# A change to a kernel

A Trainium2 kernel in raw Bass. Each change is traced through the code before it is run; then its result is given, and at the end why.

## The inputs

From the reference program:

~~~python
D_MODEL = 1024
BATCH = 1
SEQ = 512
DEPTH = 2
EPS = 1e-6
ROPE_THETA = 10000.0
NEG = -1e30
TINY = 1e-30
Q_BLOCK = 128
NSA_HEADS = 8
NSA_KV_GROUPS = 2
NSA_HEAD_DIM = 64
CMP_BLOCK = 32
CMP_STRIDE = 16
CMP_HIDDEN = 4 * NSA_HEAD_DIM
SLC_BLOCK = 64
SLC_TOPK = 16
N_LOCAL_FORCED = 2
FORCE_BONUS = 1e4
SLC_Q_BLOCK = 64
WINDOW = 512
MLA_HEADS = 8
MLA_Q_LORA = 256
MLA_KV_LORA = 128
MLA_NOPE = 64
MLA_ROPE = 32
MLA_V = 64
D_FF = 4 * D_MODEL
NSA_Q_COLS = NSA_HEADS * NSA_HEAD_DIM
NSA_KV_COLS = 2 * NSA_KV_GROUPS * NSA_HEAD_DIM
NSA_GATE_COLS = 3 * NSA_HEADS
IN_SPLITS = (NSA_Q_COLS, NSA_KV_COLS, NSA_KV_COLS, NSA_KV_COLS, NSA_GATE_COLS,
             MLA_Q_LORA, MLA_KV_LORA, MLA_ROPE, D_MODEL, D_MODEL)
IN_COLS = sum(IN_SPLITS)
kernel_name = 'hybrid_nsa_mla_gated_block'
_gather_bg = jax.vmap(jax.vmap(lambda t, i: t[i]))
_drawn_inputs = setup_inputs
def setup_inputs(seed: int = 0) -> dict:
    key = jax.random.key(seed)
    ks = jax.random.split(key, 20)
    L = DEPTH
    hd = NSA_HEAD_DIM
    def nrm(k, shape, scale):
        return jax.random.normal(k, shape, jnp.float32) * scale
    def gain(k, shape):
        return 1.0 + nrm(k, shape, 0.02)
    return {
        'x': nrm(ks[0], (BATCH, SEQ, D_MODEL), 1.0),
        'attn_norm': gain(ks[1], (L, D_MODEL)),
        'w_in': nrm(ks[2], (L, D_MODEL, IN_COLS), D_MODEL ** -0.5),
        'cmp_pe': nrm(ks[3], (L, 2, CMP_BLOCK, hd), 0.1),
        'cmp_w1': nrm(ks[4], (L, 2, CMP_BLOCK * hd, CMP_HIDDEN), (CMP_BLOCK * hd) ** -0.5),
        'cmp_w2': nrm(ks[5], (L, 2, CMP_HIDDEN, hd), CMP_HIDDEN ** -0.5),
        'nsa_w_o': nrm(ks[6], (L, NSA_Q_COLS, D_MODEL), NSA_Q_COLS ** -0.5),
        'mla_q_norm': gain(ks[7], (L, MLA_Q_LORA)),
        'mla_kv_norm': gain(ks[8], (L, MLA_KV_LORA)),
        'mla_w_uq': nrm(ks[9], (L, MLA_Q_LORA, MLA_HEADS * (MLA_NOPE + MLA_ROPE)), MLA_Q_LORA ** -0.5),
        'mla_w_ukv': nrm(ks[10], (L, MLA_KV_LORA, MLA_HEADS * (MLA_NOPE + MLA_V)), MLA_KV_LORA ** -0.5),
        'mla_w_o': nrm(ks[11], (L, MLA_HEADS * MLA_V, D_MODEL), (MLA_HEADS * MLA_V) ** -0.5),
        'w_out': nrm(ks[12], (L, D_MODEL, D_MODEL), D_MODEL ** -0.5),
        'mlp_norm': gain(ks[13], (L, D_MODEL)),
        'w_up': nrm(ks[14], (L, D_MODEL, D_FF), D_MODEL ** -0.5),
        'w_down': nrm(ks[15], (L, D_FF, D_MODEL), D_FF ** -0.5),
        'final_norm': gain(ks[16], (D_MODEL,)),
    }
def setup_inputs(seed=0):
    import zlib
    import numpy as np
    out = dict(_drawn_inputs(seed))
    spreads = {}
    factors = {'attn_norm': 8.0,
     'cmp_pe': 2.711,
     'mla_q_norm': 8.0,
     'mla_kv_norm': 8.0,
     'final_norm': 2.846}
    for name, (base, spread) in spreads.items():
        noise = np.random.default_rng([zlib.crc32(name.encode()), seed]).standard_normal(out[name].shape)
        drawn = base * np.exp(spread * noise) if base else spread * noise
        out[name] = jnp.asarray(drawn.astype(out[name].dtype))
    for name, factor in factors.items():
        out[name] = (out[name] * factor).astype(out[name].dtype)
    return out
~~~

## The kernel

This version passes the check below. Parts that the changes do not touch are left out, as marked.

~~~python
from contextlib import ExitStack
import concourse.bass as bass
from concourse import mybir
F32 = mybir.dt.float32
R32 = mybir.dt.float32r
BF16 = mybir.dt.bfloat16
ACT = mybir.ActivationFunctionType
ALU = mybir.AluOpType
AX = mybir.AxisListType
P = 128
L = 2
S = 512
D = 1024
KT = D // P
QT = S // P
HD = 64
HEADS = 8
PAIRS = HEADS // 2
N_CMP = 31
NC = 32
EPS = 1e-6
TINY = 1e-30
# ... lines 23 to 32 stand in the diff
U_OUT = U_WO + KT
U_MLP = U_OUT + KT
QUARTERS = 4
U_QUARTER = 2 * KT
NU = U_MLP + QUARTERS * U_QUARTER
TILE = {item: g for g, item in enumerate(p for p in PREFIX if p[0] in ("Q", "GATE", "KS", "KW", "KC", "VC", "MISC", "CQ"))}
G_MLA = len(TILE)
G_OUT = G_MLA + 4 * PAIRS
G_MLP = G_OUT + KT
NG = G_MLP + QUARTERS * U_QUARTER
ROPED = [("Q", 0), ("Q", 1), ("Q", 2), ("Q", 3), ("KS", 0), ("KW", 0), ("KC", 0)]
NGATE = 2 * KT
WUSED0 = 2
GFREE0 = KT + 2
PR_ATTN, PR_MLP, PR_QN, PR_KVN, PR_PE, NPAR = 0, 8, 16, 18, 19, 51
# ... lines 48 to 66 left out
class Chain:
# ... lines 68 to 72 left out
    def mark(self, ins):
        ins.then_inc(self.sem, 1)
        self.n += 1
    def wait(self):
        self.eng.wait_ge(self.sem, self.n)
def build(nc, units, params, x_in, tables, cf32, cmasks, gates_dram, out):
    ctx = ExitStack()
    with ctx:
        def sb(name, shape, dt):
            return ctx.enter_context(nc.sbuf_tensor(name, shape, dt))
# ... lines 83 to 89 left out
        xg = sb("xg", [P, 2, KT, S], R32)
        area = sb("area", [P, AREA], R32)
        area_b = sb("area_b", [P, 2 * 2 * PT_LEN], R32)
        pcT = sb("pcT", [P, 2, 2, S], R32)
        cn = sb("cn", [P, 2, 3, S], R32)
        vblk = sb("vblk", [P, 2, 4, P], R32)
        F = sb("F", [P, 8, S], F32)
        Y = sb("Y", [P, 2, S], F32)
        rs = sb("rs", [P, S], F32)
        kpe = sb("kpe", [P, S], F32)
        rope = sb("rope", [P, 3, S], F32)
        constf = sb("constf", [P, 2, P], F32)
        constb = sb("constb", [P, 3, P], BF16)
# ... lines 103 to 108 stand in the diff
        nmx = sb("nmx", [P, 4], F32)
        sums = sb("sums", [P, 4], F32)
        rsum = sb("rsum", [P, 4], F32)
        QS = area[:, 0:4096].rearrange("p (h n) -> p h n", h=HEADS)
        KN = area[:, 4096:8192].rearrange("p (g b c n) -> p b g c n", b=2, g=2, c=2)
# ... lines 114 to 117 left out
        H = area[:, 0:8192].rearrange("p (c m n) -> p c m n", c=2, m=KT)
# ... lines 119 to 123 left out
        ident, mask01 = constf[:, 0, :], constf[:, 1, :].rearrange("p (q n) -> p q n", q=QT)
# ... lines 125 to 127 left out
        G = [bank("G0"), bank("G1")]
        SB = [bank("S0"), bank("S1")]
        TP = [bank("T0"), bank("T1")]
        O = [bank("O0"), bank("O1")]
# ... lines 132 to 153 left out
        s_whi, s_wlo = sems("s_whi", "s_wlo")
        s_wused = sem("s_wused")
        s_gfree = sem("s_gfree")
        s_par = sem("s_par")
        s_sq, s_sqadd = sems("s_sq", "s_sqadd")
        s_ms, s_rms, s_rs = sems("s_ms", "s_rms", "s_rs")
        s_xhi, s_xlo = sems("s_xhi", "s_xlo")
# ... lines 161 to 164 left out
        s_tgT, s_tg, s_gt = sems("s_tgT", "s_tg", "s_gt")
        s_pe1, s_swap, s_kpe = sems("s_pe1", "s_swap", "s_kpe")
        s_csq, s_csum, s_cms, s_crms = sems("s_csq", "s_csum", "s_cms", "s_crms")
# ... lines 168 to 173 left out
        s_cs, s_cmax, s_cexp, s_cw = sems("s_cs", "s_cmax", "s_cexp", "s_cw")
# ... lines 175 to 181 left out
        s_hsq, s_hhi, s_hlo = sems("s_hsq", "s_hhi", "s_hlo")
# ... lines 183 to 203 left out
        def _(pool):
# ... lines 205 to 212 left out
            with pool.Fori(0, L) as l:
# ... lines 214 to 220 left out
                for item in PREFIX:
# ... lines 222 to 235 left out
                    if item[0] == "GATE":
# ... lines 237 to 239 left out
                        pool.dma_start(gates_dram[i], Y[:, 1, :]).then_inc(s_gst, 16)
# ... lines 241 to 251 left out
                for j, (t, e, br, qt) in enumerate(JOBS):
# ... lines 253 to 256 left out
                    pool.tensor_scalar(p, p, rsum[:, j % 4:j % 4 + 1], gt[:, qt, col:col + 1] if gated else None,
                                       ALU.mult, ALU.mult if gated else ALU.bypass).then_inc(s_scl, 1)
# ... lines 259 to 267 left out
                with pool.Fori(0, QUARTERS) as f:
                    for m in range(KT):
                        pool.wait_ge(s_gfree, l * NG + f * U_QUARTER + (G_MLP + m + 1 + GFREE0))
                        if m >= 2:
                            pool.wait_ge(s_hlo, l * (QUARTERS * KT) + f * KT + (m - 1))
                        pool.tensor_tensor(F[:, m % 2, :], Y[:, m % 2, :], Y[:, m % 2, :], ALU.mult)\
                            .then_inc(s_hsq, 1)
        @block.scalar
        def _(act):
            def split_hi(half, u):
                s = u % 2
# ... lines 279 to 293 stand in the diff
                    act.activation(rc[:, 2, :], TP[0][:, 0:QT], ACT.Sqrt, scale=1.0 / D, bias=eps)
                act.activation(F[:, 3, :], SB[0][:, :], ACT.Sqrt, scale=1.0 / D, bias=eps).then_inc(s_rms, 1)
            def jobs(l):
                for i in range(STEPS):
                    if i in QK_STEP:
# ... lines 299 to 302 left out
                    if 0 <= j < NJ:
# ... lines 304 to 307 left out
                        act.activation(pt_view(hp % 2, 0, qt), tp_view(j % 2, qt), ACT.Copy).then_inc(s_phi, 1)
# ... lines 309 to 314 left out
                    if j >= 0:
                        n, last, src, dst, tile = output_of(j)
                        if last:
                            act.wait_ge(s_pv, l * NHP + (j // QT + 1))
                            act.activation(xg[dst, 0, tile, :], O[n % 2][src, :], ACT.Copy).then_inc(s_ohi, 1)
            def mla_qk(l, p):
# ... lines 321 to 327 left out
                for e in range(2):
                    act.wait_ge(s_gfree, l * NG + (g + e + 1 + GFREE0))
                    act.activation(MQ[:, s, e, 0, :], Y[:, e, :], ACT.Copy, scale=MLA_SCALE).then_inc(s_mhi, 1)
                act.wait_ge(s_mready, l * 12 + (3 * p + 3))
                for e in range(2):
                    ins = act.activation(MK[0:64, s, e, 0, :], G[0][64 * e:64 * e + 64, :], ACT.Copy)
                ins.then_inc(s_mhi, 1)
            def mla_v(l, p):
                act.wait_ge(s_pv, l * NHP + V_AFTER[p])
                act.wait_ge(s_wused, l * NU + (U_MLA + p + 1 + WUSED0))
                act.activation(MV[p % 2][:, 0, :], G[1][:, :], ACT.Copy).then_inc(s_mhi, 1)
            def gate_tanh(l, i):
                act.wait_ge(s_gfree, l * NG + (TILE["GATE", i] + 1 + GFREE0))
                act.activation(Y[:, 1, :], Y[:, 1, :], ACT.Tanh, scale=0.5).then_inc(s_ty, 1)
# ... lines 342 to 347 stand in the diff
                    split_hi(half, u + 1)
                def q_hi(r):
                    act.wait_ge(s_roped, l * 7 + (r + 1))
                    q = F[:, 3 + r % 2, :]
                    act.activation(QS[0:64, 2 * r, :], q[0:64], ACT.Copy, scale=NSA_SCALE)
                    act.activation(QS[64:128, 2 * r + 1, :], q[64:128], ACT.Copy, scale=NSA_SCALE).then_inc(s_rhi, 1)
# ... lines 354 to 360 left out
                def v_hi():
                    act.wait_ge(s_rs, l * 2 + 1)
                    act.wait_ge(s_wused, l * NU + (UNIT["V", 1] + 1 + WUSED0))
# ... lines 364 to 370 left out
                def copies(kind):
# ... lines 372 to 374 left out
                    else:
                        act.wait_ge(s_gfree, l * NG + (TILE["VC", 0] + 1 + GFREE0))
# ... lines 377 to 386 left out
                def nsa_gates():
                    act.wait_ge(s_tgT, l + 1)
                    act.activation(gt[:, :, :], TP[1][:, 0:QT * 24].rearrange("p (q n) -> p q n", q=QT), ACT.Tanh,
                                   scale=0.5).then_inc(s_tg, 1)
                def swap_key():
                    act.wait_ge(s_pe1, l + 1)
                    act.activation(F[64:96, 4, :], kpe[96:128, :], ACT.Copy)
                    act.activation(F[96:128, 4, :], kpe[64:96, :], ACT.Copy).then_inc(s_swap, 1)
                def c_squares():
                    act.wait_ge(s_gfree, l * NG + (TILE["CQ", 2] + 1 + GFREE0))
                    act.wait_ge(s_kpe, l + 1)
                    for c in range(3):
                        act.activation(F[:, 3 + c, :], F[:, c, :], ACT.Square).then_inc(s_csq, 1)
                def c_roots():
                    act.wait_ge(s_cms, l + 1)
                    act.activation(F[:, 3, :], SB[0][:, :], ACT.Sqrt, scale=1.0 / 256, bias=eps)
                    act.activation(F[:, 4, :], SB[1][:, :], ACT.Sqrt, scale=1.0 / 128, bias=eps).then_inc(s_crms, 1)
                def c_hi():
                    for c in range(3):
                        act.wait_ge(s_cf, l * 3 + (c + 1))
                        act.activation(cn[:, 0, c, :], F[:, c, :], ACT.Copy).then_inc(s_chi, 1)
                def hidden(kind):
                    act.wait_ge(s_wused, l * NU + (UNIT["W1", 4 * kind + 3] + 1 + WUSED0))
                    act.activation(F[0:64, 7, 256 * kind:256 * kind + 256], O[kind][0:64, 0:256], ACT.Tanh, scale=0.5)\
                        .then_inc(s_ht, 1)
                def hidden_hi(kind):
                    act.wait_ge(s_hT, l * 2 + (kind + 1))
                    hT = TP[kind][:, 0:128]
                    if kind == 0:
                        act.activation(HK[:, 0, :, :].rearrange("p j n -> p (j n)"), hT, ACT.Copy, scale=0.5)\
                            .then_inc(s_hThi, 1)
                    else:
                        dst = HV[:, 0, :, :, :].rearrange("p j g (r n) -> p (j g) r n", n=NC)
                        src = hT.rearrange("p (a n) -> p a n", n=NC).unsqueeze(2).broadcast_to([P, 4, 4, NC])
                        act.activation(dst, src, ACT.Copy, scale=0.5).then_inc(s_hThi, 1)
                def kc_hi():
                    act.wait_ge(s_wused, l * NU + (UNIT["W2K", 0] + 1 + WUSED0))
                    act.activation(kcmp[:, 0, :], SB[0][:, 0:64], ACT.Copy).then_inc(s_kchi, 1)
                def vc_hi():
                    act.wait_ge(s_wused, l * NU + (UNIT["W2V", 0] + 1 + WUSED0))
                    for gr in range(2):
                        for b in range(4):
# ... lines 429 to 436 stand in the diff
                        root(l * 2, True)
                    if (name, i) == ("GATE", 7):
                        blocks_hi(0)
                    if (name, i) == ("V", 0):
                        copies(1)
                    if (name, i) == ("MISC", 0):
# ... lines 443 to 466 stand in the diff
                            q_hi(i)
                        elif i < 6:
# ... lines 469 to 477 stand in the diff
                jobs(l)
                for m in range(KT):
                    ahead(U_WO + m)
                    act.wait_ge(s_mg, l * KT + (m + 1))
# ... lines 482 to 497 stand in the diff
            chain = Chain(dve, s_dvec)
            def split_lo(half, u):
                s = u % 2
                dve.wait_ge(s_whi, half * 2 + (u + 1))
                dve.tensor_tensor(wsplit[:, s, 1, :], stage[:, s, :], wsplit[:, s, 0, :], ALU.subtract)\
# ... lines 503 to 520 stand in the diff
                    chain.mark(dve.reciprocal(rc[:, 0, :], rc[:, 2, :]))
                    chain.wait()
                    dve.tensor_scalar(rc[:, 1, :], rc[:, 0, :], 0.5, None, ALU.mult)
                dve.reciprocal(rs[:, :], F[:, 3, :]).then_inc(s_rs, 1)
                dve.wait_ge(s_const, 80)
                dve.wait_ge(s_rs, n + 1)
            def jobs(l):
                for i in range(STEPS):
# ... lines 529 to 533 left out
                    if 0 <= j < NJ:
                        dve.wait_ge(s_exp, l * NJ + (j + 1))
                        dve.reciprocal(rsum[:, j % 4:j % 4 + 1], sums[:, j % 4:j % 4 + 1]).then_inc(s_rsum, 1)
# ... lines 537 to 554 left out
            def mla_qk(l, p):
# ... lines 556 to 564 left out
                for e in range(2):
                    dve.wait_ge(s_mready, l * 12 + (3 * p + e + 1))
                    dve.tensor_tensor(Y[:, e, :], G[e][:, :], tabM, ALU.mult).then_inc(s_gfree, 1)
                for e in range(2):
                    dve.wait_ge(s_mhi, l * NMHI + (hi0 + e + 1))
                    rest(MQ[:, s, e, 1, :], Y[:, e, :], MLA_SCALE, MQ[:, s, e, 0, :]).then_inc(s_mlo, 1)
                dve.wait_ge(s_mhi, l * NMHI + (hi0 + 3))
                for e in range(2):
                    ins = dve.tensor_tensor(MK[0:64, s, e, 1, :], G[0][64 * e:64 * e + 64, :], MK[0:64, s, e, 0, :],
                                            ALU.subtract)
                ins.then_inc(s_gfree, 1)
            def mla_v(l, p):
                dve.wait_ge(s_mhi, l * NMHI + (MHI0[p] + (5 if p < 2 else 4)))
                dve.tensor_tensor(MV[p % 2][:, 1, :], G[1][:, :], MV[p % 2][:, 0, :], ALU.subtract).then_inc(s_gfree, 1)
            dve.sem_inc(s_gfree, GFREE0)
            dve.memset(eps, EPS).then_inc(s_init, 1)
# ... lines 581 to 586 stand in the diff
                    split_lo(half, u + 1)
                def evac(item, dst):
                    dve.wait_ge(s_wused, l * NU + (UNIT[item] + 1 + WUSED0))
                    dve.tensor_tensor(dst, G[TILE[item] % 2][:, :], rs[:, :], ALU.mult).then_inc(s_gfree, 1)
                def own(item):
                    dve.wait_ge(s_gfree, l * NG + (TILE[item] + 1 + GFREE0))
                def q_lo(r):
                    dve.wait_ge(s_rhi, l * 6 + (r + 1))
                    q = F[:, 3 + r % 2, :]
                    rest(QS[64:128, 2 * r, :], q[0:64], NSA_SCALE, QS[0:64, 2 * r, :])
                    rest(QS[0:64, 2 * r + 1, :], q[64:128], NSA_SCALE, QS[64:128, 2 * r + 1, :]).then_inc(s_rlo, 1)
                def rotated(r):
# ... lines 599 to 601 left out
                    chain.wait()
                    dve.tensor_tensor(F[:, 3 + r % 2, :], F[:, 2, :], F[:, r % 2, :], ALU.add).then_inc(s_roped, 1)
# ... lines 604 to 631 left out
                def key_products():
                    own(("MISC", 0))
                    dve.wait_ge(s_kl, l * 2 + 2)
                    dve.tensor_tensor(kpe[64:128, :], Y[64:128, 0, :], tabM[64:128, :], ALU.mult).then_inc(s_pe1, 1)
                def key_sum():
                    dve.wait_ge(s_swap, l + 1)
                    dve.tensor_tensor(kpe[64:128, :], kpe[64:128, :], F[64:128, 4, :], ALU.add).then_inc(s_kpe, 1)
                def nsa_gates():
                    dve.wait_ge(s_tg, l + 1)
                    dve.tensor_scalar(gt[:, :, :], gt[:, :, :], 0.5, 0.5, ALU.mult, ALU.add).then_inc(s_gt, 1)
                def c_norm():
                    dve.wait_ge(s_crms, l + 1)
                    chain.wait()
                    for c in range(3):
                        gain = par[:, PR_QN + c:PR_QN + c + 1]
                        dve.scalar_tensor_tensor(F[:, c, :], F[:, c, :], gain, F[:, 3 + c // 2, :],
                                                 ALU.mult, ALU.mult).then_inc(s_cf, 1)
                def c_lo():
                    for c in range(3):
                        dve.wait_ge(s_chi, l * 3 + (c + 1))
                        dve.tensor_tensor(cn[:, 1, c, :], F[:, c, :], cn[:, 0, c, :], ALU.subtract).then_inc(s_clo, 1)
                def hidden(kind):
                    h = F[0:64, 7, 256 * kind:256 * kind + 256]
                    dve.wait_ge(s_ht, l * 2 + (kind + 1))
                    dve.scalar_tensor_tensor(h, h, 1.0, O[kind][0:64, 0:256], ALU.add, ALU.mult).then_inc(s_hs, 1)
                def hidden_lo(kind):
                    dve.wait_ge(s_hThi, l * 2 + (kind + 1))
                    hT = TP[kind][:, 0:128]
                    if kind == 0:
                        rest(HK[:, 1, :, :].rearrange("p j n -> p (j n)"), hT, 0.5,
                             HK[:, 0, :, :].rearrange("p j n -> p (j n)")).then_inc(s_hTlo, 1)
                    else:
                        hi = HV[:, 0, :, :, :].rearrange("p j g (r n) -> p (j g) r n", n=NC)
                        lo = HV[:, 1, :, :, :].rearrange("p j g (r n) -> p (j g) r n", n=NC)
                        for r in range(4):
                            ins = rest(lo[:, :, r, :], hT.rearrange("p (a n) -> p a n", n=NC), 0.5, hi[:, :, r, :])
                        ins.then_inc(s_hTlo, 1)
                def kc_lo():
                    dve.wait_ge(s_kchi, l * 2 + 1)
                    dve.tensor_tensor(kcmp[:, 1, :], SB[0][:, 0:64], kcmp[:, 0, :], ALU.subtract).then_inc(s_kclo, 1)
                def vc_lo():
                    dve.wait_ge(s_kchi, l * 2 + 2)
                    for gr in range(2):
                        for b in range(4):
                            rows, cols = slice(32 * b, 32 * b + 32), slice(64 * (b % 2), 64 * (b % 2) + 64)
                            ins = dve.tensor_tensor(vblk[rows, 1, 2 * gr + b // 2, cols],
# ... lines 678 to 687 stand in the diff
                    if u == 0:
                        norm_end(l * 2, True)
                    if item in ROPED:
                        r = ROPED.index(item)
                        evac(item, Y[:, 0, :])
                        own(item)
                        chain.mark(dve.tensor_tensor(F[:, 2, :], Y[:, 0, :], cosN, ALU.mult))
                        if 1 <= r <= 4:
# ... lines 696 to 708 stand in the diff
                        if i > 0:
                            dve.wait_ge(s_gst, l * (16 * NGATE) + 16 * i)
                        evac(item, Y[:, 1, :])
                        if i < 7:
                            rotated(i)
# ... lines 714 to 720 left out
                        if i == 10:
                            chain.mark(dve.reciprocal(F[:, 4, :], F[:, 4, :]))
                        if i == 11:
                            c_norm()
                    if name == "VC":
                        evac(item, Y[:, 0, :])
                    if item == ("V", 1):
                        blocks(1)
                    if name == "MISC":
                        v_lo()
                        blocks_lo(1)
# ... lines 732 to 773 stand in the diff
                dve.wait_ge(s_gst, (l + 1) * (16 * NGATE))
                jobs(l)
                def merged_lo(m):
                    dve.wait_ge(s_mghi, l * KT + (m + 1))
                    rest(H[:, 1, m, :], F[:, 6 + m % 2, :], 0.5, H[:, 0, m, :]).then_inc(s_mglo, 1)
                for m in range(KT):
                    ahead(U_WO + m)
                    dve.wait_ge(s_wused, l * NU + (U_WO + m + 1 + WUSED0))
                    dve.wait_ge(s_gld[m % 2], l * 128 + 32 * (m // 2 + 1))
                    dve.scalar_tensor_tensor(F[:, 4 + m % 2, :], F[:, m % 2, :], 1.0, SB[m % 2][:, :], ALU.add, ALU.mult)
                    dve.scalar_tensor_tensor(F[:, 6 + m % 2, :], F[:, 2 + m % 2, :], 1.0, TP[m % 2][:, :], ALU.add,
                                             ALU.mult).then_inc(s_mab, 1)
# ... lines 786 to 788 left out
                    dve.tensor_tensor(F[:, 6 + m % 2, :], F[:, 6 + m % 2, :], F[:, 4 + m % 2, :], ALU.add)\
                        .then_inc(s_mg, 1)
                merged_lo(KT - 1)
                for m in range(KT):
# ... lines 793 to 818 stand in the diff
                                         ALU.mult, ALU.mult).then_inc(s_fin, 1)
        @block.tensor
        def _(pe):
            def three(dst, a, b, first, last, check=False):
                pe.matmul(dst, a(0), b(0), start=first, stop=False, skip_group_check=check)
# ... lines 824 to 829 left out
            def tile(dst, u, t, first=None):
                for k in range(KT):
                    if first is not None:
                        first(k)
                    ins = three(dst, wtile(u, k), rows(t, k), k == 0, k == KT - 1)
                ins.then_inc(s_wused, 1)
            def mean_square(n, columns):
                pe.wait_ge(s_sqadd, n * KT + KT)
                if columns:
                    for tt in range(QT):
                        pe.matmul(TP[0][:, tt:tt + 1], F[:, 2, tt * P:(tt + 1) * P], ones[:, 0:1], start=True, stop=True)
                pe.matmul(SB[0][:, :], ones[:, :], F[:, 2, :], start=True, stop=True).then_inc(s_ms, 1)
            pe.sem_inc(s_wused, WUSED0)
            pe.wait_ge(s_init, 4)
            pe.wait_ge(s_const, 80)
            with pe.Fori(0, L) as l:
                def unit(u):
                    pe.wait_ge(s_wlo, l * NU + (u + 1))
                def free(g):
                    pe.wait_ge(s_gfree, l * NG + (g + 1 + GFREE0 - 2))
# ... lines 850 to 853 left out
                def values_of(hf):
# ... lines 855 to 859 left out
                                        wtile(UNIT["V", hf], k, 256),
                                        hf == 0 and k == 0 and tt % 2 == 0, hf == 1 and k == 3, True)
                    ins.then_inc(s_wused, 1)
# ... lines 863 to 874 left out
                def hidden_T(kind):
                    pe.wait_ge(s_hs, l * 2 + (kind + 1))
                    pe.sem_inc(s_carry, 1)
                    for c in range(2):
                        ins = pe.transpose(TP[kind][:, 64 * c:64 * c + 64],
                                           F[0:64, 7, 256 * kind + P * c:256 * kind + P * c + P], ident[0:64, 0:64])
                    ins.then_inc(s_hT, 1)
                def hidden(i):
                    kind = i // 4
                    if i % 4 == 0:
                        pe.wait_ge(s_tblo, l * 2 + (kind + 1))
                    unit(UNIT["W1", i])
                    for c in range(4):
                        j = 4 * (i % 4) + c
                        ins = three(O[kind][0:64, 0:256], lambda b: TB[:, kind, b, j, :], wtile(UNIT["W1", i], c, 256),
                                    j == 0, j == 15)
                    ins.then_inc(s_wused, 1)
                def compressed_keys():
# ... lines 893 to 896 left out
                        ins = three(SB[0][:, 0:64], wtile(UNIT["W2K", 0], c), lambda b: HK[:, b, c, :], c == 0, c == 1)
                    ins.then_inc(s_wused, 1)
                def compressed_values():
# ... lines 900 to 904 left out
                                        wtile(UNIT["W2V", 0], c, 64), c == 0, c == 1)
                    ins.then_inc(s_wused, 1)
                def compressed_scores():
                    pe.wait_ge(s_kclo, l * 2 + 2)
                    pe.wait_ge(s_rlo, l * 4 + 4)
                    for i in range(2):
# ... lines 911 to 920 left out
                        ins.then_inc(s_cs, 1)
                def weights_T():
                    pe.wait_ge(s_cw, l * 2 + 2)
# ... lines 924 to 928 left out
                for item in PREFIX:
# ... lines 930 to 932 left out
                    elif name == "W1":
                        hidden(i)
                    elif name == "W2K":
                        compressed_keys()
                    elif name == "W2V":
                        compressed_values()
                    else:
                        project(TILE[item], UNIT[item],
                                (lambda k: pe.wait_ge(s_xlo, l * 16 + (k + 1))) if item == ("Q", 0) else None)
                    if item == ("Q", 0):
# ... lines 943 to 952 stand in the diff
                weights_T()
                def scores(i):
                    t, e, br, qt = JOBS[i]
                    w = (qt + 1) * P
                    dst = SB[i % 2]
# ... lines 958 to 963 left out
                    else:
                        if qt == 0:
                            pe.wait_ge(s_mlo, l * NMLO + (MLO0[t] + (1 if t < 2 else 0) + e + 1))
                            pe.wait_ge(s_gfree, l * NG + (G_MLA + 4 * t + 3 + GFREE0))
# ... lines 968 to 977 left out
                def values(hp, kt):
# ... lines 979 to 982 left out
                    if kt == 0:
# ... lines 984 to 986 left out
                        if opens and not nsa:
                            pe.wait_ge(s_const, 80)
                            pe.wait_ge(s_gfree, l * NG + (G_MLA + 4 * t + 4 + GFREE0))
# ... lines 990 to 1002 left out
                def mla_qk(p):
# ... lines 1004 to 1011 left out
                    three(G[0][:, :], wtile(u, 4), rows(cn, 2), True, True).then_inc(s_mready, 1)
                def mla_v(p):
# ... lines 1014 to 1018 left out
                    ins.then_inc(s_wused, 1)
# ... lines 1020 to 1036 left out
                for m in range(KT):
# ... lines 1038 to 1040 left out
                    for k in range(KT):
                        dst = (SB if k < 4 else TP)[m % 2][:, :]
                        ins = three(dst, wtile(U_WO + m, k), rows(xg, k), k % 4 == 0, k % 4 == 3)
                    ins.then_inc(s_wused, 1)
                for m in range(KT):
                    unit(U_OUT + m)
# ... lines 1047 to 1064 stand in the diff
    w = w[:, cols]
    return np.ascontiguousarray(w.reshape(-1, P, w.shape[1]).transpose(1, 0, 2)).reshape(P, -1)
def _units(w):
    import numpy as np
    r = np.arange
    slabs = np.zeros((L * NU + 2, P, 1024), np.float32)
    for l in range(L):
        n = l * NU
# ... lines 1073 to 1155 left out
~~~

## The check

Each version is built for the chip and then run in the instruction-level simulator with its race detector on. The run must end, and the outputs must be finite and agree with the reference within bounds. A version can fail by a data race, a semaphore race, a deadlock, NaN or inf, wrong values, a read of memory that it has not written, or a refusal by the build. The simulator fills memory that was never written with NaN and refuses most reads of bytes that still belong to an earlier tile.

## Change 1, to the kernel above

~~~diff
--- before.py
+++ after.py
@@ -23,10 +23,10 @@
 NSA_SCALE = HD ** -0.5
 MLA_SCALE = 96 ** -0.5
 PREFIX = [("Q", 0), ("GATE", 0), ("Q", 1), ("GATE", 1), ("Q", 2), ("GATE", 2), ("Q", 3), ("GATE", 3), ("KS", 0), ("GATE", 4),
-          ("KW", 0), ("GATE", 5), ("KC", 0), ("GATE", 6), ("VC", 0), ("GATE", 7), ("V", 0), ("V", 1), ("MISC", 0),
-          ("CQ", 0), ("CQ", 1), ("CQ", 2), ("W1", 0), ("W1", 1), ("W1", 2), ("W1", 3), ("GATE", 8),
-          ("W1", 4), ("W1", 5), ("W1", 6), ("W1", 7), ("GATE", 9), ("GATE", 10), ("W2K", 0), ("GATE", 11),
-          ("W2V", 0), ("GATE", 12), ("GATE", 13), ("GATE", 14), ("GATE", 15)]
+          ("KW", 0), ("GATE", 5), ("KC", 0), ("GATE", 6), ("VC", 0), ("GATE", 7), ("V", 0), ("W1", 0), ("V", 1), ("W1", 1),
+          ("MISC", 0), ("W1", 2), ("CQ", 0), ("W1", 3), ("CQ", 1), ("W1", 4), ("CQ", 2), ("W1", 5), ("GATE", 8),
+          ("W1", 6), ("GATE", 9), ("W1", 7), ("GATE", 10), ("W2K", 0), ("GATE", 11), ("W2V", 0), ("GATE", 12),
+          ("GATE", 13), ("GATE", 14), ("GATE", 15)]
 UNIT = {item: u for u, item in enumerate(PREFIX)}
 U_MLA = len(PREFIX)
 U_WO = U_MLA + PAIRS
@@ -103,6 +103,7 @@
         ones = sb("ones", [P, P], F32)
         par_all = sb("par_all", [P, L * NPAR + KT], F32)
         par = sb("par", [P, NPAR], F32)
+        nextgain = sb("nextgain", [P, KT], F32)
         rc = sb("rc", [P, 3, QT], F32)
         gt = sb("gt", [P, QT, 24], F32)
         small = sb("small", [P, 4, 17], F32)
@@ -279,15 +280,12 @@
                 act.wait_ge(s_w[s], half * 16 + (u // 2 + 1) * 16)
                 act.wait_ge(s_wused, half * 2 + (u + 1))
                 act.activation(wsplit[:, s, 0, :], stage[:, s, :], ACT.Copy).then_inc(s_whi, 1)
-            def squares(n, x_ready, gains):
-                for m in range(KT):
-                    act.wait_ge(s_gfree, x_ready + m)
-                    if m >= 2:
-                        act.wait_ge(s_sqadd, n * KT + (m - 1))
-                    act.activation(F[:, m % 2, :], x[:, m, :], ACT.Square).then_inc(s_sq, 1)
-                    if gains is not None:
-                        act.activation(xg[:, 0, m, :], x[:, m, :], ACT.Copy, scale=par[:, gains + m:gains + m + 1])\
-                            .then_inc(s_xhi, 1)
+            def square(n, m, x_ready, gain):
+                act.wait_ge(s_gfree, x_ready)
+                if m >= 2:
+                    act.wait_ge(s_sqadd, n * KT + (m - 1))
+                act.activation(F[:, m % 2, :], x[:, m, :], ACT.Square).then_inc(s_sq, 1)
+                act.activation(xg[:, 0, m, :], x[:, m, :], ACT.Copy, scale=gain).then_inc(s_xhi, 1)
             def root(n, columns):
                 act.wait_ge(s_ms, n + 1)
                 if columns:
@@ -342,6 +340,8 @@
             act.wait_ge(s_const, 80)
             act.wait_ge(s_init, 4)
             split_hi(0, 0)
+            for m in range(KT):
+                square(0, m, GFREE0 - KT + (m + 1), par_all[:, PR_ATTN + m:PR_ATTN + m + 1])
             with act.Fori(0, L) as l:
                 half = l * (NU // 2)
                 def ahead(u):
@@ -429,8 +429,11 @@
                             dst = vblk[32 * b:32 * b + 32, 0, 2 * gr + b // 2, 64 * (b % 2):64 * (b % 2) + 64]
                             ins = act.activation(dst, SB[1][32 * b:32 * b + 32, 64 * gr:64 * gr + 64], ACT.Copy)
                     ins.then_inc(s_kchi, 1)
+                def compressed_exp():
+                    for i in range(2):
+                        act.wait_ge(s_cmax, l * 2 + (i + 1))
+                        act.activation(F[:, 6 + i, :], F[:, 4 + i, :], ACT.Exp).then_inc(s_cexp, 1)
                 act.wait_ge(s_par, l + 1)
-                squares(l * 2, l * NG + (GFREE0 - KT + 1), PR_ATTN)
                 for u, (name, i) in enumerate(PREFIX):
                     ahead(u)
                     if u == 0:
@@ -443,24 +446,25 @@
                         v_hi()
                         blocks_hi(1)
                     if (name, i) == ("CQ", 1):
+                        hidden(0)
                         nsa_gates()
                         swap_key()
-                    if (name, i) == ("W1", 0):
+                    if (name, i) == ("CQ", 2):
+                        hidden_hi(0)
+                    if (name, i) == ("W1", 5):
                         c_squares()
-                    if (name, i) == ("GATE", 8):
-                        hidden(0)
-                    if (name, i) == ("W1", 5):
-                        hidden_hi(0)
                     if (name, i) == ("GATE", 9):
-                        hidden(1)
                         c_roots()
                     if (name, i) == ("GATE", 10):
+                        hidden(1)
+                    if (name, i) == ("GATE", 11):
                         hidden_hi(1)
-                    if (name, i) == ("GATE", 11):
                         kc_hi()
                     if (name, i) == ("GATE", 12):
                         vc_hi()
                         c_hi()
+                    if (name, i) == ("GATE", 14):
+                        compressed_exp()
                     if name == "GATE":
                         gate_tanh(l, i)
                         if i < 4:
@@ -469,9 +473,6 @@
                             k_hi(i - 4)
                         elif i == 6:
                             copies(0)
-                for i in range(2):
-                    act.wait_ge(s_cmax, l * 2 + (i + 1))
-                    act.activation(F[:, 6 + i, :], F[:, 4 + i, :], ACT.Exp).then_inc(s_cexp, 1)
                 for gr in range(2):
                     act.wait_ge(s_cT, l * 2 + (gr + 1))
                     act.activation(pcT[:, gr, 0, :], TP[gr][:, :], ACT.Copy).then_inc(s_cThi, 1)
@@ -482,16 +483,22 @@
                     act.activation(H[:, 0, m, :], F[:, 6 + m % 2, :], ACT.Copy, scale=0.5).then_inc(s_mghi, 1)
                 for m in range(KT):
                     ahead(U_OUT + m)
-                squares(l * 2 + 1, l * NG + (G_OUT + 1 + GFREE0), PR_MLP)
-                root(l * 2 + 1, False)
-                with act.Fori(0, QUARTERS) as f:
-                    half_f = l * (NU // 2) + f * KT
-                    for m in range(2 * KT):
-                        split_hi(half_f, U_MLP + m + 1)
-                        if m < KT:
-                            act.wait_ge(s_gfree, l * NG + f * U_QUARTER + (G_MLP + m + 1 + GFREE0))
-                            act.activation(H[:, 0, m, :], Y[:, m % 2, :], ACT.Square).then_inc(s_hhi, 1)
-            squares(L * 2, L * NG + (GFREE0 - KT + 1), None)
+                    square(l * 2 + 1, m, l * NG + (G_OUT + m + 1 + GFREE0), par[:, PR_MLP + m:PR_MLP + m + 1])
+                def up(f):
+                    for m in range(KT):
+                        split_hi(l * (NU // 2) + f * KT, U_MLP + m + 1)
+                        if isinstance(f, int) and m == 0:
+                            root(l * 2 + 1, False)
+                        act.wait_ge(s_gfree, l * NG + f * U_QUARTER + (G_MLP + m + 1 + GFREE0))
+                        act.activation(H[:, 0, m, :], Y[:, m % 2, :], ACT.Square).then_inc(s_hhi, 1)
+                up(0)
+                with act.Fori(0, QUARTERS - 1) as f:
+                    for m in range(KT):
+                        split_hi(l * (NU // 2) + f * KT, U_MLP + KT + m + 1)
+                    up(f + 1)
+                for m in range(KT):
+                    split_hi(l * (NU // 2) + (QUARTERS - 1) * KT, U_MLP + KT + m + 1)
+                    square(l * 2 + 2, m, (l + 1) * NG + (GFREE0 - KT + m + 1), nextgain[:, m:m + 1])
             root(L * 2, False)
         @block.vector
         def _(dve):
@@ -503,18 +510,15 @@
                     .then_inc(s_wlo, 1)
             def rest(out_ap, full, scale, hi):
                 return dve.scalar_tensor_tensor(out_ap, full, scale, hi, ALU.mult, ALU.subtract)
-            def norm_sum(n, gains):
-                for m in range(KT):
-                    dve.wait_ge(s_sq, n * KT + (m + 1))
-                    if m == 0:
-                        dve.tensor_copy(F[:, 2, :], F[:, 0, :]).then_inc(s_sqadd, 1)
-                    else:
-                        dve.wait_ge(s_sqadd, n * KT + m)
-                        dve.tensor_tensor(F[:, 2, :], F[:, 2, :], F[:, m % 2, :], ALU.add).then_inc(s_sqadd, 1)
-                    if gains is not None:
-                        dve.wait_ge(s_xhi, n * KT + (m + 1))
-                        rest(xg[:, 1, m, :], x[:, m, :], par[:, gains + m:gains + m + 1], xg[:, 0, m, :])\
-                            .then_inc(s_xlo, 1)
+            def norm_sum(n, m, gain):
+                dve.wait_ge(s_sq, n * KT + (m + 1))
+                if m == 0:
+                    dve.tensor_copy(F[:, 2, :], F[:, 0, :]).then_inc(s_sqadd, 1)
+                else:
+                    dve.wait_ge(s_sqadd, n * KT + m)
+                    dve.tensor_tensor(F[:, 2, :], F[:, 2, :], F[:, m % 2, :], ALU.add).then_inc(s_sqadd, 1)
+                dve.wait_ge(s_xhi, n * KT + (m + 1))
+                rest(xg[:, 1, m, :], x[:, m, :], gain, xg[:, 0, m, :]).then_inc(s_xlo, 1)
             def norm_end(n, columns):
                 dve.wait_ge(s_rms, n + 1)
                 if columns:
@@ -581,6 +585,8 @@
             dve.wait_ge(s_const, 80)
             dve.tensor_copy(constb[:, :, :].rearrange("p c n -> p (c n)"), F[:, 4, 0:3 * P]).then_inc(s_init, 1)
             split_lo(0, 0)
+            for m in range(KT):
+                norm_sum(0, m, par_all[:, PR_ATTN + m:PR_ATTN + m + 1])
             with dve.Fori(0, L) as l:
                 half = l * (NU // 2)
                 def ahead(u):
@@ -678,10 +684,40 @@
                                                     SB[1][rows, 64 * gr:64 * gr + 64],
                                                     vblk[rows, 0, 2 * gr + b // 2, cols], ALU.subtract)
                     ins.then_inc(s_kclo, 1)
+                def compressed_max():
+                    for i in range(2):
+                        dve.wait_ge(s_cs, l * 2 + (i + 1))
+                        sc = O[i][:, :].rearrange("p (a n) -> p a n", n=NC)
+                        chain.mark(dve.tensor_reduce(small[:, i, 0:16], sc, AX.X, ALU.max, negate=True))
+                        chain.wait()
+                        dve.tensor_tensor(F[:, 4 + i, :].rearrange("p (a n) -> p a n", n=NC), sc,
+                                          small[:, i, 0:16].unsqueeze(2).broadcast_to([P, 16, NC]), ALU.add).then_inc(s_cmax, 1)
+                def compressed_weights():
+                    dve.wait_ge(s_gt, l + 1)
+                    for i in range(2):
+                        dve.wait_ge(s_cexp, l * 2 + (i + 1))
+                        e4 = F[:, 6 + i, :].rearrange("p (q h n) -> p q h n", q=2, h=HEADS)
+                        e3 = F[:, 6 + i, :].rearrange("p (a n) -> p a n", n=NC)
+                        m4 = mask01[:, 2 * i:2 * i + 2, :].unsqueeze(2).broadcast_to([P, 2, HEADS, NC])
+                        tot = small[:, 2 + i, 0:16]
+                        chain.mark(dve.tensor_tensor(e4, e4, m4, ALU.mult))
+                        chain.wait()
+                        chain.mark(dve.tensor_reduce(tot, e3, AX.X, ALU.add))
+                        chain.wait()
+                        chain.mark(dve.tensor_scalar(tot, tot, TINY, None, ALU.max))
+                        chain.wait()
+                        chain.mark(dve.reciprocal(tot, tot))
+                        chain.wait()
+                        chain.mark(dve.tensor_tensor(tot.rearrange("p (q h) -> p q h", q=2),
+                                                     tot.rearrange("p (q h) -> p q h", q=2),
+                                                     gt[:, 2 * i:2 * i + 2, 0:HEADS], ALU.mult))
+                        chain.wait()
+                        dve.tensor_tensor(e3, e3, tot.unsqueeze(2).broadcast_to([P, 16, NC]), ALU.mult).then_inc(s_cw, 1)
                 chain.restart()
+                dve.wait_ge(s_xlo, l * 16 + 8)
+                dve.tensor_copy(nextgain[:, :], par_all[:, bass.ds(l * NPAR + NPAR, KT)])
                 dve.tensor_copy(par[:, :], par_all[:, bass.ds(l * NPAR, NPAR)]).then_inc(s_par, 1)
                 dve.wait_ge(s_par, l + 1)
-                norm_sum(l * 2, PR_ATTN)
                 for u, item in enumerate(PREFIX):
                     name, i = item
                     ahead(u)
@@ -696,13 +732,17 @@
                             q_lo(r - 1)
                     if name == "GATE":
                         if i == 8:
-                            hidden(0)
-                        if i == 9:
+                            dve.wait_ge(s_csq, l * 3 + 2)
+                            dve.tensor_tensor(F[:, 3, :], F[:, 3, :], F[:, 4, :], ALU.add).then_inc(s_csum, 1)
+                        if i == 10:
                             hidden(1)
-                        if i == 10:
+                        if i == 11:
                             hidden_lo(1)
-                        if i == 11:
                             kc_lo()
+                        if i == 13:
+                            compressed_max()
+                        if i == 15:
+                            compressed_weights()
                         if i == 12:
                             vc_lo()
                             c_lo()
@@ -732,42 +772,14 @@
                         evac(item, Y[:, 0, :])
                         key_products()
                     if name == "CQ":
+                        if i == 1:
+                            hidden(0)
+                        if i == 2:
+                            hidden_lo(0)
                         evac(item, F[:, i, :])
                         if i == 1:
                             nsa_gates()
                             key_sum()
-                    if item == ("W1", 1):
-                        dve.wait_ge(s_csq, l * 3 + 2)
-                        dve.tensor_tensor(F[:, 3, :], F[:, 3, :], F[:, 4, :], ALU.add).then_inc(s_csum, 1)
-                    if item == ("W1", 5):
-                        hidden_lo(0)
-                for i in range(2):
-                    dve.wait_ge(s_cs, l * 2 + (i + 1))
-                    sc = O[i][:, :].rearrange("p (a n) -> p a n", n=NC)
-                    chain.mark(dve.tensor_reduce(small[:, i, 0:16], sc, AX.X, ALU.max, negate=True))
-                    chain.wait()
-                    dve.tensor_tensor(F[:, 4 + i, :].rearrange("p (a n) -> p a n", n=NC), sc,
-                                      small[:, i, 0:16].unsqueeze(2).broadcast_to([P, 16, NC]), ALU.add).then_inc(s_cmax, 1)
-                dve.wait_ge(s_gt, l + 1)
-                for i in range(2):
-                    dve.wait_ge(s_cexp, l * 2 + (i + 1))
-                    e4 = F[:, 6 + i, :].rearrange("p (q h n) -> p q h n", q=2, h=HEADS)
-                    e3 = F[:, 6 + i, :].rearrange("p (a n) -> p a n", n=NC)
-                    m4 = mask01[:, 2 * i:2 * i + 2, :].unsqueeze(2).broadcast_to([P, 2, HEADS, NC])
-                    tot = small[:, 2 + i, 0:16]
-                    chain.mark(dve.tensor_tensor(e4, e4, m4, ALU.mult))
-                    chain.wait()
-                    chain.mark(dve.tensor_reduce(tot, e3, AX.X, ALU.add))
-                    chain.wait()
-                    chain.mark(dve.tensor_scalar(tot, tot, TINY, None, ALU.max))
-                    chain.wait()
-                    chain.mark(dve.reciprocal(tot, tot))
-                    chain.wait()
-                    chain.mark(dve.tensor_tensor(tot.rearrange("p (q h) -> p q h", q=2),
-                                                 tot.rearrange("p (q h) -> p q h", q=2),
-                                                 gt[:, 2 * i:2 * i + 2, 0:HEADS], ALU.mult))
-                    chain.wait()
-                    dve.tensor_tensor(e3, e3, tot.unsqueeze(2).broadcast_to([P, 16, NC]), ALU.mult).then_inc(s_cw, 1)
                 for gr in range(2):
                     dve.wait_ge(s_cThi, l * 2 + (gr + 1))
                     dve.tensor_tensor(pcT[:, gr, 1, :], TP[gr][:, :], pcT[:, gr, 0, :], ALU.subtract).then_inc(s_cTlo, 1)
@@ -793,26 +805,30 @@
                     ahead(U_OUT + m)
                     dve.wait_ge(s_wused, l * NU + (U_OUT + m + 1 + WUSED0))
                     dve.tensor_tensor(x[:, m, :], x[:, m, :], G[(G_OUT + m) % 2][:, :], ALU.add).then_inc(s_gfree, 1)
-                norm_sum(l * 2 + 1, PR_MLP)
-                norm_end(l * 2 + 1, False)
-                with dve.Fori(0, QUARTERS) as f:
-                    half_f = l * (NU // 2) + f * KT
-                    for m in range(2 * KT):
-                        split_lo(half_f, U_MLP + m + 1)
-                        dve.wait_ge(s_wused, half_f * 2 + (U_MLP + m + 1 + WUSED0))
-                        if m < KT:
-                            dve.scalar_tensor_tensor(Y[:, m % 2, :], G[m % 2][:, :], 0.0, rs[:, :], ALU.max, ALU.mult)\
-                                .then_inc(s_gfree, 1)
-                        else:
-                            k = m - KT
-                            dve.tensor_tensor(x[:, k, :], x[:, k, :], G[m % 2][:, :], ALU.add).then_inc(s_gfree, 1)
-                        if m < KT:
-                            dve.wait_ge(s_hhi, l * (QUARTERS * KT) + f * KT + (m + 1))
-                            dve.wait_ge(s_hsq, l * (QUARTERS * KT) + f * KT + (m + 1))
-                            dve.tensor_tensor(H[:, 1, m, :], F[:, m % 2, :], H[:, 0, m, :], ALU.subtract)\
-                                .then_inc(s_hlo, 1)
-            dve.wait_ge(s_gfree, L * NG + GFREE0)
-            norm_sum(L * 2, None)
+                    norm_sum(l * 2 + 1, m, par[:, PR_MLP + m:PR_MLP + m + 1])
+                def up(f):
+                    for m in range(KT):
+                        split_lo(l * (NU // 2) + f * KT, U_MLP + m + 1)
+                        if isinstance(f, int) and m == 0:
+                            norm_end(l * 2 + 1, False)
+                        dve.wait_ge(s_wused, l * NU + f * U_QUARTER + (U_MLP + m + 1 + WUSED0))
+                        dve.scalar_tensor_tensor(Y[:, m % 2, :], G[m % 2][:, :], 0.0, rs[:, :], ALU.max, ALU.mult)\
+                            .then_inc(s_gfree, 1)
+                        dve.wait_ge(s_hhi, l * (QUARTERS * KT) + f * KT + (m + 1))
+                        dve.wait_ge(s_hsq, l * (QUARTERS * KT) + f * KT + (m + 1))
+                        dve.tensor_tensor(H[:, 1, m, :], F[:, m % 2, :], H[:, 0, m, :], ALU.subtract).then_inc(s_hlo, 1)
+                def down(f, k):
+                    split_lo(l * (NU // 2) + f * KT, U_MLP + KT + k + 1)
+                    dve.wait_ge(s_wused, l * NU + f * U_QUARTER + (U_MLP + KT + k + 1 + WUSED0))
+                    dve.tensor_tensor(x[:, k, :], x[:, k, :], G[k % 2][:, :], ALU.add).then_inc(s_gfree, 1)
+                up(0)
+                with dve.Fori(0, QUARTERS - 1) as f:
+                    for k in range(KT):
+                        down(f, k)
+                    up(f + 1)
+                for k in range(KT):
+                    down(QUARTERS - 1, k)
+                    norm_sum(l * 2 + 2, k, nextgain[:, k:k + 1])
             norm_end(L * 2, False)
             for m in range(KT):
                 dve.scalar_tensor_tensor(final[m], x[:, m, :], par_all[:, L * NPAR + m:L * NPAR + m + 1], rs[:, :],
@@ -943,10 +959,11 @@
                         mean_square(l * 2, True)
                     if item == ("CQ", 0):
                         gates_T()
+                    if item == ("CQ", 1):
+                        hidden_T(0)
                     if item == ("GATE", 8):
-                        hidden_T(0)
                         c_mean_squares()
-                    if item == ("GATE", 9):
+                    if item == ("GATE", 10):
                         hidden_T(1)
                     if item == ("GATE", 12):
                         compressed_scores()
@@ -1047,18 +1064,27 @@
                     free(G_OUT + m)
                     tile(G[m % 2][:, :], U_OUT + m, H,
                          (lambda k: pe.wait_ge(s_mglo, l * KT + (k + 1))) if m == 0 else None)
-                mean_square(l * 2 + 1, False)
-                with pe.Fori(0, QUARTERS) as f:
-                    for m in range(2 * KT):
+                def up(f):
+                    for m in range(KT):
                         u = U_MLP + m
                         pe.wait_ge(s_wlo, l * NU + f * U_QUARTER + (u + 1))
                         pe.wait_ge(s_gfree, l * NG + f * U_QUARTER + (G_MLP + m + 1 + GFREE0 - 2))
-                        if m < KT:
-                            tile(G[m % 2][:, :], u, xg, (lambda k: pe.wait_ge(s_xlo, l * 16 + (8 + k + 1))) if m == 0 else None)
-                        else:
-                            tile(G[m % 2][:, :], u, H,
-                                 (lambda k: pe.wait_ge(s_hlo, l * (QUARTERS * KT) + f * KT + (k + 1)))
-                                 if m == KT else None)
+                        tile(G[m % 2][:, :], u, xg,
+                             (lambda k: pe.wait_ge(s_xlo, l * 16 + (8 + k + 1))) if isinstance(f, int) and m == 0 else None)
+                        if isinstance(f, int) and m == 0:
+                            mean_square(l * 2 + 1, False)
+                def down(f):
+                    for m in range(KT):
+                        u = U_MLP + KT + m
+                        pe.wait_ge(s_wlo, l * NU + f * U_QUARTER + (u + 1))
+                        pe.wait_ge(s_gfree, l * NG + f * U_QUARTER + (G_MLP + KT + m + 1 + GFREE0 - 2))
+                        tile(G[m % 2][:, :], u, H,
+                             (lambda k: pe.wait_ge(s_hlo, l * (QUARTERS * KT) + f * KT + (k + 1))) if m == 0 else None)
+                up(0)
+                with pe.Fori(0, QUARTERS - 1) as f:
+                    down(f)
+                    up(f + 1)
+                down(QUARTERS - 1)
             mean_square(L * 2, False)
 def _columns(w, cols):
     import numpy as np
~~~

### Trace

1. Hunks in order.
- PREFIX: the W1 units are interleaved from ("V",0) on. The TILE order is unchanged; the UNIT numbers shift.
- `nextgain` [P,8] F32 is new.
- ACT `squares` becomes `square(n,m,...)`, which always writes `xg[:,0,m]`. It touches s_gfree, s_sqadd, s_sq, s_xhi.
- ACT runs `square(0,m)` before the layer loop, with gain from `par_all`.
- ACT `compressed_exp` (F4,F5 to F6,F7) moves to GATE 14. `hidden`, `hidden_hi`, `c_squares` move.
- The ACT MLP loop splits into `up` and a down part; the squares run inside U_OUT and the last quarter.
- DVE `norm_sum(n,m,gain)` mirrors this, with a prologue call.
- DVE `compressed_max` runs at GATE 13 and `compressed_weights` at GATE 15. A wait on s_xlo and the `nextgain` copy are added.
- DVE `hidden`, `hidden_lo` and the s_csum add move. The MLP splits into `up` and `down`. The wait `s_gfree >= L*NG+GFREE0` goes.
- PE `hidden_T(0)` moves to CQ 1 and `hidden_T(1)` to GATE 10. `mean_square` moves after the first up tile.

2. Numbers. PREFIX has 40 items, so U_MLA=40, U_WO=44, U_OUT=52, U_MLP=60, NU=124. TILE has 28 items, so G_MLA=28, G_OUT=44, G_MLP=52, NG=116. GFREE0=10.

3. `nextgain`: the copy reads `par_all` columns 51..58 for l=0 and 102..109 for l=1. The width is 2*51+8=110, so both are in bounds. Does the rewrite at l=1 overtake the layer-0 readers? `dve.wait_ge(s_xlo, l*16+8)` waits for 24. Layer 0 gives 8 (prologue) + 8 (n=1) + 8 (n=2) = 24, and each `rest` follows its s_xhi wait, so both readers are complete. ACT then waits on `s_par`, which the next DVE copy increments.

4. Prologue squares: x_ready runs 3..10, met by the initial `sem_inc(s_gfree, 10)`. ACT has waited `s_const >= 80` and `s_init >= 4`. The loads of x and `par_all` are left out. The s_sq, s_sqadd and s_xhi counts go by n*8+m, with n in order 0,1,2,3,4, so they agree. PE's Q0 wait `l*16+k+1` gives 17..24 at l=1, the n=2 increments.

5. `square(l*2+1, m)` in U_OUT writes F0/F1 and `xg[:,0,m]` after `s_gfree >= l*116+44+m+1+10`, which is 55 for l=0, m=0. That increment is the x add for m. The add follows U_OUT tile 0 on PE, which waited `s_mglo` up to 8. All WO matmuls reading xg and all DVE reads of F0/F1 are therefore done.

6. `norm_sum` reads `x[:,m]` in `rest` after the DVE add to the same x. It waits on `s_sq`, and ACT raised that after waiting on the add's s_gfree, so the read-after-write is ordered. The same chain replaces the removed `s_gfree` wait at the end. At m=0, F2 is written after the WO loop's reads; those completed before `s_mab` and the later s_mg/s_mglo chain.

7. `up(0)`, deadlock question. PE runs tile 60, then `mean_square` (s_sqadd ≥ 16, already given in U_OUT). ACT runs split_hi(61), which waits `s_wused >= 62`, given at unit 59 (59+1+2), and then `root`. DVE runs split_lo(61), `norm_end`, then evac of 60. No cycle forms. Pool writes F0 after s_gfree 63, later than norm_sum's last read of F1. PE's read of F2 is complete before s_ms.

8. Last quarter, l=0. ACT waits `116+2+m+1` = 119+m. DVE's down(3,k) increment is 10+52+48+8+k+1 = 119+k, which matches. F0 was last read by the s_hlo subtract, and PE's first down tile waits s_hlo to 32 before that add. xg's last PE readers, up(3), precede down(3) tile 0 in matmul order, and the Trainium skill, "PSUM — Partial Sum Buffer", states matmuls complete in program order. ACT does split_hi(u+1) and then waits for add m; DVE does split_lo(u+1), the add and norm_sum. PE tile m needs only split m, so this runs.

9. Compression hidden state. W1,0 now runs after V,0. It waits `s_tblo >= 1`: ACT `blocks_hi(0)` is at GATE 7, and the DVE side is left out. W1,4 waits `s_tblo >= 2`, from `blocks_lo(1)` at MISC, which comes earlier. The O[0] group interleaves with V,1, MISC and CQ0. The destination banks in `values_of` are left out.

10. `hidden(0)` at CQ1 waits for W1,3 (unit 23), which precedes CQ1 (unit 24). DVE `hidden(0)` runs before evac of CQ1, and PE `hidden_T(0)` runs after CQ1. It writes TP[0]. `gates_T` is read from `TP[1]`, a different bank. ACT `hidden_hi(0)` and DVE `hidden_lo(0)` at CQ2 are chained by s_hThi. Whether TP[0] is free of V's readers depends on left-out lines.

11. c path. ACT `c_squares` at W1,5 waits for the CQ2 evac and for s_kpe (DVE at CQ1). The DVE add at GATE 8 waits s_csq ≥ 2. PE `c_mean_squares` runs after GATE 8's projection, and `c_roots` at GATE 9. The PE W2K write to SB[0] must follow the `c_roots` reads. W2K is unit 33, and it needs s_wlo for split 33, which ACT issues at GATE 10 after `c_roots`. That orders it through s_whi on the same FIFO engine. W2V into SB[1] comes later still.

12. W2K needs HK (`hidden_lo(0)`, CQ2). W2V is unit 35, after GATE 11, and needs `hidden_lo(1)` at DVE GATE 11. That needs ACT `hidden_hi(1)` at GATE 11, after `ahead` (split 35 needs units ≤ 33 done) and PE `hidden_T(1)` after GATE 10. That in turn needs DVE `hidden(1)` at GATE 10, ACT `hidden(1)` at GATE 10, and unit 31. The chain is acyclic.

13. `compressed_max` at GATE 13 writes F4, F5. `c_norm` read F3/F4 at GATE 11. DVE `c_lo` at GATE 12 waits s_chi, from ACT `c_hi`, which waited s_cf, so `c_norm` is complete. `compressed_scores` overwrites O[1] after s_kclo 2, later than DVE `hidden(1)`.

14. `compressed_exp` at GATE 14 writes F7. PE's `hidden_T(1)` read of F7 completed before s_hT, which ACT waited for at GATE 11. `compressed_weights` at GATE 15 waits s_cexp. ACT GATE 14 runs split 39, exp, then tanh after the evac of GATE 14; DVE GATE 14 needs nothing from GATE 15. No cycle.

15. Semaphore expressions such as `l*NU + (f+1)*16 + const` use two loop registers, as the pool loop does. Operands stay in SBUF, with at most one PSUM input per DVE instruction.

16. No printed line gives a fault. The riskiest new access is the ACT write of F0 and `xg[:,0,m]` inside the last quarter, closed by `act.wait_ge(s_gfree, x_ready)` together with PE's s_hlo wait. The remaining doubt lies in the unprinted V banks beside the O[0] group and TP[0]. The forecast is a pass.

Verdict before the run: it passes the check (chance of passing: 62 in 100).

### Result

The version passed the check.

## Why change 1 passed

A near version failed with a data race:

~~~text
RaceCondition: Single-core race (core 0)
WRITE(nextgain) without proper synchronization with prior op READ(nextgain) which is DVE instruction #761, but this WRITE is only synchronized with DVE instructions through #759.
[cut]
~~~

From that version to this one:

~~~diff
--- before.py
+++ after.py
@@ -715,4 +715,5 @@
                         dve.tensor_tensor(e3, e3, tot.unsqueeze(2).broadcast_to([P, 16, NC]), ALU.mult).then_inc(s_cw, 1)
                 chain.restart()
+                dve.wait_ge(s_xlo, l * 16 + 8)
                 dve.tensor_copy(nextgain[:, :], par_all[:, bass.ds(l * NPAR + NPAR, KT)])
                 dve.tensor_copy(par[:, :], par_all[:, bass.ds(l * NPAR, NPAR)]).then_inc(s_par, 1)
~~~

The most fragile access is the rewrite of `nextgain` at the top of layer 1: `dve.tensor_copy(nextgain[:, :], par_all[:, bass.ds(l * NPAR + NPAR, KT)])`. Layer 0 ends on DVE with `norm_sum(l * 2 + 2, k, nextgain[:, k:k + 1])`, whose final `rest(...)` reads `nextgain` as a scalar and increments `s_xlo`.

`dve.wait_ge(s_xlo, l * 16 + 8)` orders the two. At l=1 it waits for 24: 8 from the prologue, 8 from n=1 and 8 from n=2. The 24th increment is the completion of that last `rest`. ACT's reads in `square` are covered already, because each `rest` follows `dve.wait_ge(s_xhi, ...)`.

The near version lacks only this wait. Its message names WRITE(nextgain) against a READ by DVE instruction #761, synchronized only through #759. DVE reads `nextgain` only in `rest`. The first seven of those reads precede the last x add, whose completion DVE has seen through ACT's `s_gfree` wait and `s_sq`. That leaves the last `rest` of layer 0 as #761.

The deciding rule comes from the message: program order on DVE does not order a write after an earlier read by the same engine; a semaphore wait or an explicit drain must. The Trainium skill, "VectorE: DVE Perf Modes", measures only the same-engine read-after-write case, so the effect of this write-after-read on a chip is not run.

The trace in hindsight. Step 3 decided it: it raised the overwrite of `nextgain` and closed it with `dve.wait_ge(s_xlo, l * 16 + 8)` = 24. One clause of step 8 is false: a down tile on PE needs more than split m, since it also waits on `s_gfree` for the evacuation two tiles back and, at m=0, on `s_hlo`. Both come earlier on DVE, so the step's conclusion holds. Step 16 ranked the F0/`xg` write riskiest, while the near run failed on `nextgain`.

Steps 4, 5, 9, 10, 12 and 13 rested partly on left-out lines. Step 11 took ScalarE queue order as completion order. Step 15 leaned on the pool loop as precedent. The pass settles, in the simulator only, the doubts over the V banks beside O[0] and over TP[0].

To carry over. When a change adds an SBUF buffer that is refilled at the top of a raw-Bass loop and read at the end of the previous trip, check that a semaphore wait or an explicit drain orders the refill after the last reader even when both are on DVE, and count a waited value including prologue increments.
